# A change to a kernel

A Trainium2 kernel in raw Bass. Each change is traced through the code before it is run; then its result is given, and at the end why.

## The inputs

From the reference program:

~~~python
D_MODEL = 2048
BATCH = 1
SEQ = 256
DEPTH = 1
CHUNK = 64
Q_BLOCK = 128
MIX_WIDTH = D_MODEL
MLA_HEADS = 8
MLA_Q_RANK = 512
MLA_KV_RANK = 256
MLA_NOPE_DIM = 128
MLA_ROPE_DIM = 64
MLA_V_DIM = 128
FOX_HEADS = 8
FOX_HEAD_DIM = 128
D_FF = 5632
MACARON_WEIGHT = 0.5
ROPE_THETA = 10000.0
EPS = 1e-6
N_MOD = 9
FOX_WIDTH = FOX_HEADS * FOX_HEAD_DIM
IN_SIZES = (MLA_Q_RANK, MLA_KV_RANK, MLA_ROPE_DIM, FOX_WIDTH, FOX_WIDTH, FOX_WIDTH, FOX_HEADS)
IN_WIDTH = sum(IN_SIZES)
IN_OFFSETS = tuple(int(v) for v in np.cumsum(IN_SIZES)[:-1])
kernel_name = "hybrid_mla_fox_macaron_adaln_block"
_drawn_inputs = setup_inputs
def setup_inputs(seed: int = 0) -> dict:
    key = jax.random.key(seed)
    ks = jax.random.split(key, 32)
    f32 = jnp.float32
    L, D = DEPTH, D_MODEL
    def w(k, shape, fan_in, mult=1.0):
        return jax.random.normal(k, shape, f32) * (mult * fan_in ** -0.5)
    def gain(k, dim):
        return 1.0 + 0.05 * jax.random.normal(k, (L, dim), f32)
    return {
        "x": jax.random.normal(ks[0], (BATCH, SEQ, D), f32),
        "c": jax.random.normal(ks[1], (BATCH, D), f32),
        "w_ada": w(ks[2], (L, D, N_MOD * D), D, 0.5),
        "b_ada": 0.02 * jax.random.normal(ks[3], (L, N_MOD * D), f32),
        "g_ffn1_pre": gain(ks[4], D),
        "g_ffn1_post": gain(ks[5], D),
        "w1_gate": w(ks[6], (L, D, D_FF), D),
        "w1_up": w(ks[7], (L, D, D_FF), D),
        "w1_down": w(ks[8], (L, D_FF, D), D_FF),
        "g_mix_pre": gain(ks[9], D),
        "g_mix_post": gain(ks[10], D),
        "w_in": w(ks[11], (L, D, IN_WIDTH), D),
        "b_forget": jax.random.uniform(ks[12], (L, FOX_HEADS), f32, 1.0, 4.0),
        "g_q_a": gain(ks[13], MLA_Q_RANK),
        "w_uq": w(ks[14], (L, MLA_Q_RANK, MLA_HEADS * (MLA_NOPE_DIM + MLA_ROPE_DIM)), MLA_Q_RANK),
        "g_kv_a": gain(ks[15], MLA_KV_RANK),
        "w_ukv": w(ks[16], (L, MLA_KV_RANK, MLA_HEADS * (MLA_NOPE_DIM + MLA_V_DIM)), MLA_KV_RANK),
        "w_o": w(ks[17], (L, MIX_WIDTH, D), MIX_WIDTH),
        "g_ffn2_pre": gain(ks[18], D),
        "g_ffn2_post": gain(ks[19], D),
        "w2_gate": w(ks[20], (L, D, D_FF), D),
        "w2_up": w(ks[21], (L, D, D_FF), D),
        "w2_down": w(ks[22], (L, D_FF, D), D_FF),
    }
def setup_inputs(seed=0):
    import zlib
    import numpy as np
    out = dict(_drawn_inputs(seed))
    spreads = {}
    factors = {'g_ffn1_pre': 5.306,
     'g_ffn1_post': 6.992,
     'g_mix_pre': 3.447,
     'g_mix_post': 3.882,
     'g_q_a': 8.0,
     'g_kv_a': 6.447,
     'g_ffn2_pre': 5.647,
     'g_ffn2_post': 8.0}
    for name, (base, spread) in spreads.items():
        noise = np.random.default_rng([zlib.crc32(name.encode()), seed]).standard_normal(out[name].shape)
        drawn = base * np.exp(spread * noise) if base else spread * noise
        out[name] = __import__('jax').numpy.asarray(drawn.astype(out[name].dtype))
    for name, factor in factors.items():
        out[name] = (out[name] * factor).astype(out[name].dtype)
    return out
~~~

## The kernel

This version passes the check below. Parts that the changes do not touch are left out, as marked.

~~~python
from contextlib import ExitStack
import numpy as np
import concourse.bass as bass
from concourse import mybir
F32 = mybir.dt.float32
F32R = mybir.dt.float32r
BF16 = mybir.dt.bfloat16
ALU = mybir.AluOpType
ACT = mybir.ActivationFunctionType
AX_X = mybir.AxisListType.X
P = 128
SEQ = 256
TT = SEQ // P
D = 2048
KD = D // P
FF = 5632
Q_RANK, KV_RANK = 512, 256
NOPE, ROPE, DV = 128, 64, 128
HEADS = 8
# ... lines 20 to 23 left out
NB = 512
FB = FF // NB
DB = D // NB
QK = NOPE + ROPE
MLA_SCALE = float(QK) ** -0.5
FOX_SCALE = float(P) ** -0.5
MASKED = -1e38
C_ID, C_TRI, C_ONE = 0, P, 2 * P
# ... lines 32 to 36 left out
V_ROWS = 246
# ... lines 38 to 40 left out
OPEN = 8
OPEN_FF = OPEN // 2
WOVEN = "WW" + 6 * "AAW" + 4 * "AW" + 16 * "AW" + 16 * "AW" + 4 * "W"
def pattern(n_w, ada_after):
    seq = []
    for u in range(n_w):
        seq.append(("W", u))
        for _ in range(ada_after.count(u)):
            seq.append(("A", sum(k == "A" for k, _ in seq)))
    return seq
def woven(text):
    return [(kind, text[:n].count(kind)) for n, kind in enumerate(text)]
class Block:
    def __init__(self, at, seq, products, slot0=None):
        self.r, self.w, self.a, self.g, self.m = at["r"], at["w"], at["a"], at["g"], at["m"]
        self.seq = seq
        self.nw = sum(k == "W" for k, _ in seq)
        self.na = len(seq) - self.nw
        at["r"] += len(seq)
        at["w"] += self.nw
        self.w_end = at["w"]
        at["a"] += self.na
        at["g"] += products
        self.slot0 = slot0
        assert slot0 is not None or self.na % 8 == 0
        self.sums = [q for q in range(N_MOD * DB) if self.a <= 8 * q + 7 < at["a"]]
        self.slots = [self.slot_of(8 * q - self.a) for q in self.sums]
        at["m"] += bool(self.sums)
    def r_of(self, u):
        return self.r + self.seq.index(("W", u))
    def r_sums(self):
        return self.r + self.seq.index(("A", 8 * self.sums[-1] + 7 - self.a)) + 1
    def quarter(self, u):
        return (self.a + u) // 8, (self.a + u) % 8
    def slot_of(self, u):
        return u // 8 if self.slot0 is None else (self.quarter(u)[0] - self.slot0) % 2
def make_plan():
    at = dict(r=0, w=0, a=0, g=0, m=0)
    pl = {}
    pl["pre"] = [Block(at, woven(WOVEN.count("W") * "W"), 3 * OPEN)]
    at["a"] += 2 * KD * DB // 2
    gu_ada = pattern(16, [4, 5, 7, 8, 10, 11, 13, 14])
    gu = pattern(16, [])
# ... lines 84 to 98 stand in the diff
    pl["down2"] = [Block(at, pattern(22, []), 1) for _ in range(DB)]
    assert at["a"] == 8 * N_MOD * DB
    order = [kind for blocks in sorted(pl.values(), key=lambda v: v[0].r) for b in blocks for kind, _ in b.seq]
    assert len(order) == at["r"]
    tp, owner = {}, []
    def fills(name, n, by):
        tp[name] = len(owner)
# ... lines 106 to 122 left out
def build(nc, A, const, out):
    pl, tp, taken, order = make_plan()
    ctx = ExitStack()
    with ctx:
        def sb(name, shape, dt=F32):
            return ctx.enter_context(nc.sbuf_tensor(name, shape, dt))
        def sem(name):
            return ctx.enter_context(nc.semaphore(name))
        mod = sb("mod", [P, N_MOD * KD])
        a_col = sb("a_col", [P, KD])
        g_col = sb("g_col", [P, KD])
# ... lines 134 to 136 left out
        with nc.sbuf_tensor("raw", [P, RING, 2, NB], F32) as raw:
# ... lines 138 to 143 left out
        acc = sb("acc", [P, 2, NB])
        tmp = sb("tmp", [P, 2, NB])
        h_hi = sb("h_hi", [P, KD, SEQ], F32R)
        h_lo = sb("h_lo", [P, KD, SEQ], F32R)
        with ExitStack() as mix:
            def mx(name, shape, dt=F32):
                return mix.enter_context(nc.sbuf_tensor(name, shape, dt))
# ... lines 151 to 156 left out
            v_mla = mx("v_mla", [P, TT, HEADS * DV])
            qnT = mx("qnT", [P, HEADS, SEQ])
            knT = mx("knT", [P, HEADS, SEQ])
# ... lines 160 to 166 stand in the diff
            start.enter_context(nc.sbuf_tensor("start_gap", [P, 8 * chunk], F32))
            part = [start.enter_context(nc.sbuf_tensor("part0", [P, OPEN_FF, TT, NB], F32))]
            start_raw = start.enter_context(nc.sbuf_tensor("start_raw", [P, START_RING, 2, NB], F32))
            part.append(start.enter_context(nc.sbuf_tensor("part1", [P, OPEN_FF, TT, NB], F32)))
# ... lines 171 to 173 left out
        msk = sb("msk", [P, 3, P], BF16)
        col = sb("col", [P, V_ROWS])
        ms = sb("ms", [P, TT])
        inv_ms = sb("inv_ms", [P, TT])
        newton = sb("newton", [P, TT])
        warm = sb("warm", [P, 1])
# ... lines 180 to 186 stand in the diff
        ident = cst[:, C_ID:C_ID + P]
        tri = cst[:, C_TRI:C_TRI + P]
# ... lines 189 to 195 stand in the diff
            return pair[1 - n % 4 // 2][:, n % 2, :]
        pair = [ctx.enter_context(nc.psum_tensor(f"pair{i}", [P, TT, NB], F32)) for i in range(2)]
        tps = ctx.enter_context(nc.psum_tensor("tps", [P, 2, NB], F32))
        mps = ctx.enter_context(nc.psum_tensor("mps", [P, 2, NB], F32))
        raw_landed = [sem(f"raw_landed{i}") for i in range(RING)]
        small_landed = sem("small_landed")
# ... lines 202 to 207 stand in the diff
        w_used = sem("w_used")
        evac = [sem(f"evac{i}") for i in range(2)]
        t_full = sem("t_full")
        t_taken = {"v": sem("t_taken_v"), "a": sem("t_taken_a")}
        t_hi = sem("t_hi")
# ... lines 213 to 219 stand in the diff
        ms_ready = sem("ms_ready")
        rstd_ready = sem("rstd_ready")
# ... lines 222 to 235 left out
        fz_v = sem("fz_v")
        fz_a = sem("fz_a")
        cum_full = sem("cum_full")
        cum_ready = sem("cum_ready")
        score_full = sem("score_full")
        nbias_ready = sem("nbias_ready")
# ... lines 242 to 260 left out
        n_th = 0
        for k, n in (("mod1", 8), ("hid1", 2 * FB), ("modmix", 8), ("qa", 2), ("kv", 1), ("mod2", 8), ("hid2", 2 * FB)):
# ... lines 263 to 271 stand in the diff
                    return b, w - b.w
        def partial(v):
            return part[v % OPEN // OPEN_FF][:, v % OPEN_FF]
        block = ctx.enter_context(nc.Block())
        @block.sync
        def _(sp):
            ada = A["w_ada"].rearrange("(p j) n -> p j n", j=KD)
            def load(r, src, n=NB, i=0, per=0, per_w=0, more=None):
                if r >= RING:
                    before = r - RING
                    assert not per or order[before:r] == order[before + per:r + per]
                    if order[before] == "W":
                        sp.wait_ge(w_used, plus(order[:before + 1].count("W"), i, per_w))
                    else:
                        sp.wait_ge(raw_used, plus(before + 1, i, per))
                sp.dma_start(raw[:, r % RING, :, 0:n], src).then_inc(raw_landed[r % RING], 16)
                if more is not None:
                    sp.dma_start(raw[:, r % RING, :, n:n + more.shape[2]], more).then_inc(raw_landed[r % RING], 16)
            def stream(b, unit, i=0, per=0, per_w=0, per_q=0):
                for n, (kind, u) in enumerate(b.seq):
                    if kind == "W":
                        src, cols, more = unit(u)
                        load(b.r + n, src, cols, i, per, per_w, more)
                    else:
                        q, j = b.quarter(u)
                        c0, j = plus(q, i, per_q) * NB, 2 * j
                        load(b.r + n, ada[:, j:j + 2, bass.ds(c0, NB)], NB, i, per, per_w)
# ... lines 299 to 316 left out
            for n in range(KD):
                load_start(n)
                if n == 4:
                    for t in range(TT):
                        sp.dma_start(x[:, t, :], A["x"][t * P:(t + 1) * P, :]).then_inc(x_landed, 16)
# ... lines 322 to 328 left out
            for f, gu, down in (("1", "gu1", "down1"), ("2", "gu2", "down2")):
# ... lines 330 to 347 left out
                for b in range(8):
                    if b == 1:
# ... lines 350 to 356 stand in the diff
                def by_head(w, width, heads, c0, c1):
                    v = w.rearrange("(k p) (h e) -> p k h e", p=P, e=width)
                    return lambda u: (v[:, 2 * u:2 * u + 2, heads, c0:c1], heads.stop - heads.start, c1 - c0)
                def load_heads(b, part):
                    for u in range(b.nw):
                        src, heads, width = part(u)
                        r = b.r + u
                        sp.wait_ge(w_used if order[r - RING] == "W" else raw_used,
                                   order[:r - RING + 1].count("W") if order[r - RING] == "W" else r - RING + 1)
                        for k in range(2):
                            sp.dma_start(raw[:, r % RING, k, :].rearrange("p (h e) -> p h e", h=heads),
                                         src[:, k]).then_inc(raw_landed[r % RING], 16)
                four = (slice(0, 4), slice(4, 8))
                load_heads(pl["uq"][0], by_head(A["w_uq"], QK, slice(0, HEADS), NOPE, QK))
                for n, heads in enumerate(four):
                    load_heads(pl["uq"][1 + n], by_head(A["w_uq"], QK, heads, 0, NOPE))
                for n, heads in enumerate(four):
# ... lines 374 to 380 stand in the diff
                for n, b in enumerate(pl["wo"]):
                    stream(b, rows_of_wo(n * NB))
            for n in range(4):
                t, c = n // 2, slice(n % 2 * XB, (n % 2 + 1) * XB)
                sp.wait_ge(x_ready, 4 * 2 + n + 1)
                sp.dma_start(out[t * P:(t + 1) * P, c], x[:, t, c]).then_inc(out_stored, 16)
            sp.wait_ge(out_stored, 16 * 4)
        @block.scalar
        def _(act):
            def hi_unit(b, u, i=0, per=0, per_w=0, n=NB):
# ... lines 391 to 394 left out
                nc.scalar.activation(w_hi[:, w % HI_RING, :, 0:n], raw[:, r % RING, :, 0:n], ACT.Copy).then_inc(hi_ready, 1)
            def square_x(k, n):
# ... lines 397 to 401 left out
                act.drain()
# ... lines 403 to 406 left out
            def normalise(k, tiles=(1,)):
                act.wait_ge(ref_ready, k + 1)
                for h in range(DB):
                    c = slice(h * NB, (h + 1) * NB)
                    for t in tiles:
                        nc.scalar.activation(y[:, t, c], x[:, t, c], ACT.Copy,
                                             scale=rstd[:, t:t + 1]).then_inc(xn_ready_a if t else xn_ready, 1)
# ... lines 414 to 543 left out
            for f, gu, down in (("1", "gu1", "down1"), ("2", "gu2", "down2")):
# ... lines 545 to 552 left out
                for start, count in RUNS[gu]:
                    b, t0 = pl[gu][start], tp["hid" + f] + 2 * (start - 1)
# ... lines 555 to 576 left out
                    break
                win = pl["win"]
# ... lines 579 to 588 stand in the diff
                    act.drain()
                    for t in range(TT):
                        nc.scalar.activation(s[:, t, 0:n], pair[b.g % 2][:, t, 0:n], ACT.Square,
                                             accum_out=ssq[:, t, 0:1]).then_inc(sq_ready, 1)
                for n in range(1, 8):
                    for u in range(8):
# ... lines 595 to 598 left out
                        if (n, u) == (4, 2):
                            act.wait_ge(fz_v, 1)
                            nc.scalar.activation(fz[:, 3], fz[:, 2], ACT.Exp, scale=-1.0).then_inc(fz_a, 1)
# ... lines 602 to 607 stand in the diff
                            elif n == 2:
                                small_squares(win[1], KV_RANK)
                            elif n <= 6:
# ... lines 611 to 617 stand in the diff
                            root(N_QA if n == 1 else N_KV)
                        hi_unit(win[n], u, n=KV_RANK + ROPE + HEADS if n == 1 else NB)
                uq, ukv, wo = pl["uq"], pl["ukv"], pl["wo"]
                def heads_of(dst, n):
                    return lambda t: dst[:, 4 * n + 2 * t:4 * n + 2 * t + 2, :].rearrange("p h t -> p (h t)")
                hi_unit(uq[0], 0)
                hi_unit(uq[0], 1)
                hi_unit(uq[1], 0)
                hi_unit(uq[1], 1)
# ... lines 627 to 639 stand in the diff
                    stage(ukv[2 + n], lambda t: v_mla[:, t, n * NB:(n + 1) * NB])
                for n in range(1, N_ATT + 6):
                    m = n - 6
                    if m >= 0:
                        act.wait_ge(o_full, m + 1)
                        nc.scalar.activation(h_hi[:, (m + HEADS) % N_ATT, :], mps[:, m % 2, 0:SEQ],
# ... lines 646 to 652 stand in the diff
                            act.wait_ge(prob_ready, m - 1)
                        if m >= 4:
                            act.wait_ge(t_full, tp["pt"] + m - 3)
# ... lines 656 to 662 stand in the diff
                    if 0 <= m < N_ATT:
                        act.wait_ge(t_full, tp["pt"] + m + 1)
                        if m >= 2:
                            act.wait_ge(o_full, m - 1)
                        nc.scalar.activation(probT[:, m % 2, :], tps[:, (tp["pt"] + m) % 2, 0:3 * P],
                                             ACT.Copy).then_inc(t_taken["a"], 1)
# ... lines 669 to 681 left out
        def _(dve):
            def lo_unit(b, u, i=0, per=0, per_w=0, n=NB):
                r, w = b.r_of(u), b.w + u
                dve.wait_ge(hi_ready, plus(w + 1, i, per_w))
                nc.vector.tensor_tensor(w_lo[:, r % RING, :, 0:n], raw[:, r % RING, :, 0:n],
                                        w_hi[:, w % HI_RING, :, 0:n], ALU.subtract).then_inc(raw_used, 1)
            def ada_unit(b, n, a, i=0, per=0):
                r, q, (_, j0) = b.r + n, b.slot_of(a), b.quarter(a)
                if j0:
                    dve.drain()
                dve.wait_ge(raw_landed[r % RING], landed(r, i, per))
                for k in range(2):
                    j = 2 * j0 + k
                    total = acc[:, q, :]
                    if k:
                        dve.drain()
                    if j == 0:
                        ins = nc.vector.tensor_scalar(total, raw[:, r % RING, k, :], c_col[:, 1, j:j + 1],
                                                      None, ALU.mult)
                    else:
                        ins = nc.vector.scalar_tensor_tensor(total, raw[:, r % RING, k, :], c_col[:, 1, j:j + 1],
                                                             total, ALU.mult, ALU.add)
                ins.then_inc(raw_used, 1)
# ... lines 705 to 727 left out
            def mod_columns(b, i=0, per_q=0):
                k, c0 = DB * len(b.sums), plus(DB * b.sums[0], i, DB * per_q)
                dve.wait_ge(sum_ready, plus(b.m + 1, i, int(per_q > 0)))
                for j in range(len(b.sums)):
                    nc.vector.tensor_reduce(ada_sum[:, j * DB:(j + 1) * DB],
                                            mps[:, j, :].rearrange("p (c k) -> p c k", c=DB), AX_X, ALU.add)
                dve.drain()
                nc.vector.tensor_tensor(mod[:, bass.ds(c0, k)], ada_sum[:, 0:k], col[:, bass.ds(c0, k)],
                                        ALU.add).then_inc(mod_ready, 1)
# ... lines 737 to 769 left out
            def scale_piece(t0, cp, gain, shift):
                dve.drain()
                dve.wait_ge(t_full, t0 + cp + 1)
                for c in range(2):
                    k, half = 2 * cp + c, slice(c * SEQ, (c + 1) * SEQ)
                    out, bank = tmp[:, cp % 2, half], tps[:, (t0 + cp) % 2, half]
# ... lines 776 to 781 left out
            def modulate(name, shift, b):
                def scale(cp):
# ... lines 784 to 805 left out
            def gain_columns(v, pre):
                nc.vector.scalar_tensor_tensor(a_col[:], mod[:, (v + 1) * KD:(v + 2) * KD], 1.0,
                                               col[:, pre:pre + KD], ALU.add, ALU.mult)
                dve.drain()
# ... lines 810 to 824 stand in the diff
                dve.wait_ge(w_used, plus(b.w_end, i, per_w))
                for t in range(TT):
                    ins = nc.vector.tensor_tensor(s[:, t, :], s[:, t, :], pair[g % 2][:, t, :], ALU.mult)
                ins.then_inc(evac[g % 2], 1)
            def lo_hid(t0, th0, c0, i=0, per_t=0):
                for k in range(2):
                    dve.wait_ge(t_hi, plus(th0 + k + 1, i, per_t))
                    nc.vector.tensor_tensor(hid_lo[:, bass.ds(c0 + 2 * k, 2), :],
                                            tps[:, (t0 + k) % 2, :].rearrange("p (c t) -> p c t", c=2),
                                            hid_hi[:, bass.ds(c0 + 2 * k, 2), :],
                                            ALU.subtract).then_inc(t_taken["v"], 1)
# ... lines 836 to 843 left out
            def branch_end(b, k, gate, gate_fill, following=None):
                for t in range(TT):
# ... lines 846 to 849 left out
                    for h in range(2):
                        c = slice(h * XB, (h + 1) * XB)
                        nc.vector.scalar_tensor_tensor(x[:, t, c], y[:, t, c], rstd[:, of_t], x[:, t, c],
                                                       ALU.mult, ALU.add).then_inc(x_ready, 1)
# ... lines 854 to 856 left out
            dve.wait_ge(c_ready, 1)
# ... lines 858 to 864 stand in the diff
            for n in range(KD):
# ... lines 866 to 872 left out
            def quarter_columns(e):
# ... lines 874 to 877 left out
                dve.drain()
                nc.vector.scalar_tensor_tensor(a_col[:, k], mod[:, KD:2 * KD][:, k], 1.0,
                                               col[:, G_PRE["ffn1"]:G_PRE["ffn1"] + KD][:, k],
                                               ALU.add, ALU.mult).then_inc(gain_ready, 1)
                dve.drain()
            quarter_columns(0)
            for kind, n in woven(WOVEN):
# ... lines 885 to 887 left out
                turn, place = divmod(n, 2 * OPEN)
# ... lines 889 to 902 left out
            for f, gu, down in (("1", "gu1", "down1"), ("2", "gu2", "down2")):
                first, th = pl[gu][0], TH["hid" + f]
                pre_v = 0 if f == "1" else 6
                if f == "2":
                    power(N_XM, D, 2)
                    normalise_tile0(N_XM)
                    dve.drain()
# ... lines 910 to 920 left out
                        run(b, {4: last_block, 7: last_hidden}, i, len(b.seq), 16)
# ... lines 922 to 929 stand in the diff
                if f == "1":
                    mod_columns(last)
                lo_hid(tp["hidlast" + f], th + 2 * (FB - 1), 4 * (FB - 1))
# ... lines 933 to 945 left out
                win = pl["win"]
# ... lines 947 to 958 left out
                def take_kv():
                    b = win[1]
                    bank = pair[b.g % 2]
# ... lines 962 to 992 left out
                def before_unit(n, u):
                    if u == 3 and win[n - 1].sums:
                        mod_columns(win[n - 1])
                    if u == 2 and n >= 4:
                        if n == 4:
                            dve.wait_ge(t_full, tp["kpe"] + 1)
# ... lines 999 to 1024 left out
                    if (n, u) == (3, 5):
                        rotate(kpe[:, 0, :, 0:half], kpe[:, 0, :, half:ROPE], kpe[:, 1, :, 0:half], kpe[:, 1, :, half:ROPE],
                               cos, sin, [P, TT, half])
                        dve.drain()
                        nc.vector.tensor_copy(kpe[:, 1, :, ROPE:], kpe[:, 1, :, 0:ROPE]).then_inc(rot_ready, 1)
                    if (n, u) == (3, 6):
# ... lines 1031 to 1046 stand in the diff
                lo_unit(uq[0], 0)
                mod_columns(win[7])
                lo_unit(uq[0], 1)
# ... lines 1050 to 1059 left out
                dve.wait_ge(evac[uq[0].g % 2], uq[0].g // 2 + 1)
# ... lines 1061 to 1066 left out
                for n in range(N_ATT + 6):
                    if n < N_ATT:
                        bank = score_bank(n)
                        dve.wait_ge(score_full, n + 1)
                        if n >= 2:
# ... lines 1072 to 1082 stand in the diff
                        nc.vector.reciprocal(rinv[:, m % 2, :], rsum[:, m % 2, :])
                        dve.drain()
                        for t in range(TT):
                            k0, k1 = (0, P) if t == 0 else (P, 3 * P)
                            ins = nc.vector.tensor_scalar(prob[:, m % 4, k0:k1], prob[:, m % 4, k0:k1],
                                                          rinv[:, m % 2, t:t + 1], None, ALU.mult)
# ... lines 1089 to 1115 stand in the diff
        @block.tensor
        def _(pe):
            def tile_products(b, u, t, lhs_hi, lhs_lo, k0, g, first, last, n=NB, added=False):
# ... lines 1119 to 1160 left out
            def fill_free(n):
                if n >= 2:
                    who, count = taken[n - 2]
                    pe.wait_ge(t_taken[who], count)
            def transposes(n, parts, free=True):
                if free:
                    fill_free(n)
                for k, src in enumerate(parts):
                    rows = src.shape[1]
                    ins = nc.tensor.transpose(tps[0:rows, n % 2, k * P:(k + 1) * P], src, ident)
                ins.then_inc(t_full, 1)
# ... lines 1172 to 1183 left out
            def start_columns(e):
                pe.wait_ge(start_used, KD * (e + 1))
# ... lines 1186 to 1195 left out
            def sum_columns(b, i=0, per=0, per_m=0):
                pe.wait_ge(raw_used, plus(b.r_sums(), i, per))
                if per_m or b.m:
                    pe.wait_ge(mod_ready, plus(b.m, i, per_m))
                for k in range(DB * len(b.sums)):
# ... lines 1201 to 1212 stand in the diff
                        ahead(u)
                    g = b.g + u // 8
# ... lines 1215 to 1224 left out
            nc.tensor.transpose(mps[:, 1, P:V_ROWS], y[0:rest, 0, P:2 * P], cst[0:rest, 0:rest]).then_inc(cols_full, 1)
            turn_x(tp["mod1"], XN["ffn1"], 0)
            pe.wait_ge(setup, 1)
            pe.wait_ge(start_used, KD - 3)
# ... lines 1229 to 1232 left out
            for v in range(4 * OPEN):
# ... lines 1234 to 1238 left out
                for half in range(2):
                    b, u = start_weight(2 * v + half)
                    if at == 0:
                        pe.wait_ge(h_ready, HR["ffn1"] + 2 * turn + half + 1)
# ... lines 1243 to 1252 left out
            for f, gu, down in (("1", "gu1", "down1"), ("2", "gu2", "down2")):
                first, t0 = pl[gu][0], tp["hid" + f]
# ... lines 1255 to 1258 left out
                pe.wait_ge(t_taken["a"], taken[t0 - 1][1])
                for start, count in RUNS[gu]:
                    before, b, at = pl[gu][start - 1], pl[gu][start], 2 * (start - 1)
                    with pe.Fori(0, count) as i:
                        def turn_last():
                            pe.wait_ge(evac[(before.g + 1) % 2], (before.g + 1) // 2 + 1 + i)
                            pe.wait_ge(t_taken["v"], by_v + at + i * 2)
                            turn_s(t0 + at, False)
                        gate_up(b, i, len(b.seq), 16, 1, after=turn_last)
# ... lines 1268 to 1275 stand in the diff
                for n, b in enumerate(pl[down]):
                    bank_free(b.g)
# ... lines 1278 to 1287 left out
                win = pl["win"]
                for n, b in enumerate(win):
                    bank_free(b.g)
                    for u in range(8):
                        if n == 0:
                            turn_ahead(tp["modmix"], XN["mix"], u)
                            pe.wait_ge(h_ready, HR["mix"] + u + 1)
                        unit(b, u, h_hi, h_lo, 2 * u, b.g, u == 0, u == 7,
                             n=KV_RANK + ROPE + HEADS if n == 1 else NB)
                        if n and u == (7 if n <= 3 else 5):
# ... lines 1298 to 1309 left out
                                transposes(tp["kpe"], [kpe[:, 1, t, :] for t in range(TT)])
                            if 3 <= n <= 6:
# ... lines 1312 to 1321 stand in the diff
                uq, ukv, wo = pl["uq"], pl["ukv"], pl["wo"]
                pe.wait_ge(h_ready, HR["kv"] + 1)
# ... lines 1324 to 1336 left out
                pe.wait_ge(rot_ready, 1 + TT)
# ... lines 1338 to 1344 stand in the diff
                    bank = score_bank(n)
                    if n >= 4:
                        pe.wait_ge(exp_ready, n - 3)
                    for t in range(TT):
                        q = slice(t * P, (t + 1) * P)
                        keys = slice(0, (t + 1) * P)
                        o = bank[:, P * t:P * t + (t + 1) * P]
                        diagonal = bank[:, P * t + t * P:P * t + (t + 1) * P]
# ... lines 1353 to 1359 stand in the diff
                            nc.tensor.matmul(diagonal, msk[:, 0, :], msk[:, 2, :], start=False, stop=False)
                            ins = nc.tensor.matmul(o, qrT[:, h // 2, q], krT[:, h % 2, keys], start=False, stop=True)
                    ins.then_inc(score_full, 1)
                def outputs(m):
# ... lines 1364 to 1375 left out
                    nc.tensor.matmul(o[:, P:SEQ], v[1], pt[:, 2 * P:3 * P], start=False, stop=True).then_inc(o_full, 1)
                wo = pl["wo"]
# ... lines 1378 to 1381 left out
                for n in range(N_ATT + 5):
# ... lines 1383 to 1395 left out
                    if n > N_ATT:
                        if n == N_ATT + 1:
# ... lines 1398 to 1404 stand in the diff
                    for u in range(0 if n else 4, 8 if n < DB - 1 else 4):
                        if n == 0:
                            pe.wait_ge(o_ready, HEADS + 2 * (u - 4) + 2)
# ... lines 1408 to 1415 stand in the diff
    j = np.arange(P)
# ... lines 1417 to 1426 left out
    for at, f in ((C_COS, np.cos), (C_SIN, np.sin)):
        v = f(ang.astype(np.float32)).astype(np.float32).reshape(TT, P, half)
        cst[:, at:at + TT * half] = v.transpose(1, 0, 2).reshape(P, TT * half)
    sel = np.zeros((P, HEADS, P), np.float32)
# ... lines 1431 to 1433 left out
def kernel(**inputs):
# ... lines 1435 to 1442 left out
    A = {}
    for name in _NAMES:
        a = np.asarray(inputs[name])
        A[name] = given(name, a if name == "c" else a.reshape(a.shape[1:]))
    rows = lambda names: np.concatenate([np.asarray(inputs[n]).reshape(-1, P) for n in names])
    cst, masks, sel = constants()
    const = {
# ... lines 1450 to 1459 left out
~~~

## The check

Each version is built for the chip and then run in the instruction-level simulator with its race detector on. The run must end, and the outputs must be finite and agree with the reference within bounds. A version can fail by a data race, a semaphore race, a deadlock, NaN or inf, wrong values, a read of memory that it has not written, or a refusal by the build. The simulator fills memory that was never written with NaN and refuses most reads of bytes that still belong to an earlier tile. The race detector takes semaphore waits and drains, with what follows from them, as order. Queue order serves between TensorE's matmuls and transposes, except in the row-tile case below; on another engine it does not order a compute instruction's write after an earlier compute instruction's read, whatever the distance. It also counts as data races, when nothing orders them, two engines on one PSUM bank and 32-partition quadrant, reads included; two matmuls from different row tiles of one tiling mode into one bank and quadrant; and two Pool instructions in which different Q7 cores both read or both write the same 16 partitions, the cores being counted from each operand's start partition. A wait on an engine's compute instruction covers its earlier compute instructions. Most reads of SBUF or PSUM bytes last written under another tensor's name are refused, padding included.

## Change 1, to the kernel above

~~~diff
--- before.py
+++ after.py
@@ -84,15 +84,17 @@
     gu_ada0 = pattern(16, list(range(8, 16)))
     open_q = at["a"] // 8
     pl["gu1"] = [Block(at, woven(text), 2, open_q) for text in ("WWAWAW", "WWAWAW", "WWAWWA", "WWAWAW")]
-    pl["gu1"] += [Block(at, gu_ada, 2) for b in range(OPEN_FF, FB)]
+    pl["gu1"] += [Block(at, gu_ada, 2) for b in range(OPEN_FF, FB - 2)]
+    more_q = at["a"] // 8
+    gu_more = [1, 3, 4, 5, 7, 8, 9, 11, 12, 13, 14, 15]
+    pl["gu1"] += [Block(at, pattern(16, gu_more), 2, more_q) for b in range(2)]
     pl["down1"] = [Block(at, pattern(22, list(range(4, 20))), 1) for n in range(DB)]
     win_q = at["a"] // 8
     win_ada = [[6, 7]] + 4 * [[1, 3, 5, 6, 7]] + 3 * [[1, 3, 4, 5, 6, 7]]
     pl["win"] = [Block(at, pattern(8, after), 1, win_q) for after in win_ada]
     pl["uq"] = [Block(at, pattern(2, []), 1) for _ in range(3)]
     pl["ukv"] = [Block(at, pattern(1, []), 1) for _ in range(4)]
-    pl["att"] = [Block(at, woven(8 * "A"), 0)]
-    wo_q = at["a"] // 8 - 1
+    wo_q = at["a"] // 8
     pl["wo"] = [Block(at, pattern(8, after), 1, wo_q)
                 for after in ([5, 6, 7, 7], [1, 3, 4, 5, 6, 7], [1, 3, 4, 5, 6, 7], [])]
     pl["gu2"] = [Block(at, gu_ada0 if b == 0 else gu_ada if b < 4 else gu, 2) for b in range(FB)]
@@ -160,7 +162,9 @@
             qrT = mx("qrT", [P, HEADS // 2, SEQ])
             krT = mx("krT", [P, 2, SEQ])
             sel = mx("sel", [P, HEADS, P])
-            cumT = mx("cumT", [P, SEQ])
+            sel_b = mx("sel_b", [P, HEADS, P], BF16)
+            lf = mx("lf", [P, TT, P])
+            cumT = mx("cumT", [P, SEQ], BF16)
         chunk = SEQ
         with ExitStack() as start:
             start_acc = start.enter_context(nc.sbuf_tensor("start_acc", [P, 2, 2, NB], F32))
@@ -180,7 +184,6 @@
         rstd = sb("rstd", [P, TT])
         kpe = sb("kpe", [P, 2, TT, 2 * ROPE])
         fz = sb("fz", [P, 5, TT, HEADS])
-        nmax = sb("nmax", [P, 2, TT])
         nbias = sb("nbias", [P, 2, TT])
         rsum = sb("rsum", [P, 2, TT])
         rinv = sb("rinv", [P, 2, TT])
@@ -189,7 +192,7 @@
         ones = cst[:, C_ONE:C_ONE + P]
         gate_mix = v_mla[:, :, :].rearrange("p t n -> p (t n)")
         q_rope = y[:, :, D - HEADS * ROPE:D]
-        gate_diag, gate_ffn = y[:, 0, :], y[:, 1, :]
+        gate_ffn = y[:, 1, :]
         prob = y[:, 0, 0:4 * 3 * P].rearrange("p (n k) -> p n k", n=4)
         probT = y[:, 1, 0:2 * 3 * P].rearrange("p (n k) -> p n k", n=2)
         def score_bank(n):
@@ -202,6 +205,7 @@
         x_landed = sem("x_landed")
         c_landed = sem("c_landed")
         sel_landed = sem("sel_landed")
+        sel_ready = sem("sel_ready")
         out_stored = sem("out_stored")
         hi_ready = sem("hi_ready")
         raw_used = sem("raw_used")
@@ -213,7 +217,7 @@
         h_ready = sem("h_ready")
         sum_ready = sem("sum_ready")
         mod_ready = sem("mod_ready")
-        dg_ready = sem("dg_ready")
+        gate_ready = sem("gate_ready")
         half_used = sem("half_used")
         sq_ready = sem("sq_ready")
         xsq_ready = sem("xsq_ready")
@@ -263,9 +267,9 @@
             TH[k] = n_th
             n_th += n
         XB = D // 2
-        DG = {"ffn1": 0, "mix": 4, "ffn2": 8}
+        GATE = {"ffn1": 0, "mix": 1, "ffn2": 2}
         N_ATT = 2 * HEADS
-        RUNS = {"gu1": ((OPEN_FF, FB - OPEN_FF),), "gu2": ((1, 1), (2, 2), (4, 1), (5, FB - 5))}
+        RUNS = {"gu1": ((OPEN_FF, FB - 2 - OPEN_FF), (FB - 2, 1), (FB - 1, 1)), "gu2": ((1, 1), (2, 2), (4, 1), (5, FB - 5))}
         def start_weight(w):
             for b in pl["pre"] + pl["gu1"]:
                 if w < b.w_end:
@@ -350,7 +354,10 @@
                         v = unit_of(w_in, kvn, kv0)
                         stream(pl["win"][1], lambda u: (v(u)[0], kvn, lg[:, 2 * u:2 * u + 2, IN_WIDTH - HEADS:IN_WIDTH]))
                         sp.wait_ge(w_used, pl["down1"][-1].w_end)
-                        sp.dma_start(sel[:], const["sel"].rearrange("k (h p) -> k h p", h=HEADS)).then_inc(sel_landed, 16)
+                        rows = const["sel"].rearrange("k (h p) -> k h p", h=HEADS)
+                        for part in range(4):
+                            src = rows[0:32] if part < 3 else rows[96:128]
+                            sp.dma_start(sel[part * 32:(part + 1) * 32], src).then_inc(sel_landed, 16)
                     else:
                         at = 0 if b == 0 else Q_RANK + kvn + (b - 2) * NB
                         stream(pl["win"][b], unit_of(w_in, NB, at))
@@ -374,7 +381,6 @@
                     load_heads(pl["ukv"][n], by_head(A["w_ukv"], NOPE + DV, heads, 0, NOPE))
                 for n, heads in enumerate(four):
                     load_heads(pl["ukv"][2 + n], by_head(A["w_ukv"], NOPE + DV, heads, NOPE, NOPE + DV))
-                stream(pl["att"][0], None)
                 def rows_of_wo(at):
                     rows = unit_of(A["w_o"], NB, at)
                     return lambda u: rows((u + 4) % 8)
@@ -579,10 +585,10 @@
                 branch_end(pl[down][-1], k_y, 1, N_X1, win[0])
                 normalise(N_X1)
                 modulate("modmix", HR["mix"], 3, win[0])
-                def stage(b, dst):
+                def stage(b, dst, scale=1.0):
                     act.wait_ge(w_used, b.w_end)
                     for t in range(TT):
-                        ins = nc.scalar.activation(dst(t), pair[b.g % 2][:, t, :], ACT.Copy)
+                        ins = nc.scalar.activation(dst(t), pair[b.g % 2][:, t, :], ACT.Copy, scale=scale)
                     ins.then_inc(evac[b.g % 2], 1)
                 def small_squares(b, n):
                     act.wait_ge(w_used, b.w_end)
@@ -602,6 +608,9 @@
                         if (n, u) == (5, 1):
                             act.wait_ge(fz_v, 2)
                             nc.scalar.activation(fz[:, 4], fz[:, 3], ACT.Ln).then_inc(fz_a, 1)
+                        if (n, u) == (6, 1):
+                            act.wait_ge(sel_landed, 16 * 4)
+                            nc.scalar.activation(sel_b[:], sel[:], ACT.Copy, scale=-FOX_SCALE).then_inc(sel_ready, 1)
                         if u == 4:
                             if n == 1:
                                 small_squares(win[0], Q_RANK)
@@ -611,7 +620,7 @@
                                 act.drain()
                                 if n > 3:
                                     act.wait_ge(t_full, tp["fqk"] + 2 * (n - 3))
-                                stage(win[n - 1], lambda t: s[:, t, :])
+                                stage(win[n - 1], lambda t: s[:, t, :], -FOX_SCALE if n <= 4 else 1.0)
                             else:
                                 stage(win[6], lambda t: fv[:, t, 0:NB])
                         if u == 6 and n <= 2:
@@ -627,13 +636,13 @@
                 stage(win[7], lambda t: fv[:, t, NB:2 * NB])
                 hi_unit(uq[2], 0)
                 hi_unit(uq[2], 1)
-                stage(uq[0], lambda t: q_rope[:, t, :])
+                stage(uq[0], lambda t: q_rope[:, t, :], -MLA_SCALE)
                 hi_unit(ukv[0], 0)
                 hi_unit(ukv[1], 0)
-                stage(uq[1], heads_of(qnT, 0))
+                stage(uq[1], heads_of(qnT, 0), -MLA_SCALE)
                 hi_unit(ukv[2], 0)
                 hi_unit(ukv[3], 0)
-                stage(uq[2], heads_of(qnT, 1))
+                stage(uq[2], heads_of(qnT, 1), -MLA_SCALE)
                 for n in range(2):
                     stage(ukv[n], heads_of(knT, n))
                 for n in range(2):
@@ -646,7 +655,6 @@
                                              ACT.Copy).then_inc(ohi_ready, 1)
                     m = n - 1
                     if m < N_ATT:
-                        scale = FOX_SCALE if m < HEADS else MLA_SCALE
                         bank = score_bank(m)
                         act.wait_ge(nbias_ready, m + 1)
                         if m >= 2:
@@ -656,7 +664,7 @@
                         for t in range(TT):
                             k0, k1 = (0, P) if t == 0 else (P, 3 * P)
                             ins = nc.scalar.activation(prob[:, m % 4, k0:k1], bank[:, k0:k1], ACT.Exp,
-                                                       bias=nbias[:, m % 2, t:t + 1], scale=scale,
+                                                       bias=nbias[:, m % 2, t:t + 1], scale=-1.0,
                                                        accum_out=rsum[:, m % 2, t:t + 1])
                         ins.then_inc(exp_ready, 1)
                     m = n - 4
@@ -810,15 +818,7 @@
                 return mod[:, v * KD:(v + 1) * KD]
             def gate_columns(v, post, weight):
                 nc.vector.scalar_tensor_tensor(g_col[:], mod[:, v * KD:(v + 1) * KD], weight,
-                                               col[:, post:post + KD], ALU.mult, ALU.mult)
-                dve.drain()
-            def diagonals(j, place, free=None):
-                if free is not None:
-                    dve.wait_ge(t_full, free + 1)
-                for k in range(4):
-                    ins = nc.vector.tensor_scalar(place[:, k * P:(k + 1) * P], ident,
-                                                  g_col[:, 4 * j + k:4 * j + k + 1], None, ALU.mult)
-                ins.then_inc(dg_ready, 1)
+                                               col[:, post:post + KD], ALU.mult, ALU.mult).then_inc(gate_ready, 1)
             def hidden(b, i=0, per_w=0, per_g=0):
                 g = b.g + 1
                 dve.wait_ge(evac[b.g % 2], plus(b.g // 2 + 1, i, per_g))
@@ -858,7 +858,8 @@
             def small_tiles():
                 dve.wait_ge(small_landed, SMALL)
                 nc.vector.tensor_copy(msk[:, 0, :], ident)
-                nc.vector.tensor_copy(msk[:, 1:3, :], y[:, 0, 2 * P:4 * P].rearrange("p (m q) -> p m q", m=2))
+                nc.vector.tensor_scalar(msk[:, 1:3, :], y[:, 0, 2 * P:4 * P].rearrange("p (m q) -> p m q", m=2),
+                                        -1.0, None, ALU.mult)
                 dve.wait_ge(cols_full, 1)
                 nc.vector.tensor_copy(col[:], mps[:, 1, 0:V_ROWS]).then_inc(setup, 1)
                 dve.wait_ge(setup, 1)
@@ -922,8 +923,6 @@
                 b0, last = pl[down][0], pl[gu][-1]
                 dve.drain()
                 gate_columns(pre_v + 2, G_POST["ffn" + f], 0.5)
-                for j in range(DB):
-                    diagonals(j, gate_diag[:, j * NB:(j + 1) * NB])
                 lo_unit(b0, 0)
                 lo_unit(b0, 1)
                 hidden(last)
@@ -1031,16 +1030,30 @@
                         nc.vector.memset(krT[ROPE:P, 0, :], 0.0)
                         nc.vector.memset(krT[0:ROPE, 1, :], 0.0)
                         nc.vector.memset(cumT[:], 0.0)
+                        nc.vector.memset(lf[:], 0.0)
                     if (n, u) == (4, 5):
                         dve.wait_ge(fz_a, 1)
                         nc.vector.tensor_scalar(fz[:, 3], fz[:, 3], 1.0, None, ALU.add).then_inc(fz_v, 1)
                     if (n, u) == (5, 4):
                         dve.wait_ge(fz_a, 2)
-                        nc.vector.scalar_tensor_tensor(fz[:, 4], fz[:, 1], 0.0, fz[:, 4], ALU.min,
-                                                       ALU.subtract).then_inc(fz_v, 1)
+                        for part in range(3):
+                            ins = nc.vector.scalar_tensor_tensor(lf[:, :, part * 32:part * 32 + HEADS], fz[:, 1], 0.0,
+                                                                 fz[:, 4], ALU.min, ALU.subtract)
+                        ins.then_inc(fz_v, 1)
                     if (n, u) == (6, 3):
                         dve.wait_ge(cum_full, 1)
-                        nc.vector.tensor_copy(cumT[0:HEADS, :], mps[0:HEADS, 1, 0:SEQ]).then_inc(cum_ready, 1)
+                        whole, left = tmp[:, 0, 0:SEQ], tmp[:, 0, SEQ:2 * SEQ]
+                        nc.vector.tensor_copy(whole, mps[:, 1, 0:SEQ])
+                        dve.drain()
+                        nc.vector.tensor_copy(cumT[:], whole)
+                        dve.drain()
+                        nc.vector.tensor_tensor(left, whole, cumT[:], ALU.subtract)
+                        dve.drain()
+                        nc.vector.tensor_copy(cumT[32:64, :], left[32:64, :])
+                        nc.vector.tensor_copy(cumT[64:96, :], left[64:96, :])
+                        dve.drain()
+                        nc.vector.tensor_tensor(cumT[64:96, :], left[64:96, :], cumT[64:96, :],
+                                                ALU.subtract).then_inc(cum_ready, 1)
                 for n in range(1, 8):
                     run(win[n], n=KV_RANK + ROPE + HEADS if n == 1 else NB, before=lambda u: before_unit(n, u))
                 uq, ukv, wo = pl["uq"], pl["ukv"], pl["wo"]
@@ -1072,11 +1085,8 @@
                             dve.wait_ge(exp_ready, n - 1)
                         for t in range(TT):
                             k0, k1 = (0, P) if t == 0 else (P, 3 * P)
-                            nc.vector.tensor_reduce(nmax[:, n % 2, t:t + 1], bank[:, k0:k1], AX_X, ALU.max)
-                        dve.drain()
-                        nc.vector.tensor_scalar(nbias[:, n % 2, :], nmax[:, n % 2, :],
-                                                -(FOX_SCALE if n < HEADS else MLA_SCALE), None,
-                                                ALU.mult).then_inc(nbias_ready, 1)
+                            ins = nc.vector.tensor_reduce(nbias[:, n % 2, t:t + 1], bank[:, k0:k1], AX_X, ALU.min)
+                        ins.then_inc(nbias_ready, 1)
                     m = n - 2
                     if 0 <= m < N_ATT:
                         dve.wait_ge(exp_ready, m + 1)
@@ -1089,27 +1099,20 @@
                         ins.then_inc(prob_ready, 1)
                     if n == N_ATT + 2:
                         gate_columns(5, G_POST["mix"], 1.0)
-                        diagonals(0, tmp[:, 0, :])
-                        diagonals(1, tmp[:, 1, :])
                     m = n - 6
                     if 0 <= m < N_ATT:
                         o = (m + HEADS) % N_ATT
                         dve.wait_ge(ohi_ready, m + 1)
                         nc.vector.tensor_tensor(h_lo[:, o, :], mps[:, m % 2, 0:SEQ], h_hi[:, o, :],
                                                 ALU.subtract).then_inc(o_ready, 1)
-                    if n < N_ATT and n % 2:
-                        ada_unit(pl["att"][0], n // 2, n // 2)
                     if 0 <= n - N_ATT < 4:
                         lo_unit(wo[0], n - N_ATT)
                 lo_unit(wo[0], 4)
-                diagonals(2, tmp[:, 0, :], tp["gatemix"])
-                diagonals(3, tmp[:, 1, :], tp["gatemix"] + 1)
                 for n, b in enumerate(wo):
                     tasks = {}
                     if n:
-                        ada = pl["att"][0] if n == 1 else wo[n - 1]
-                        if ada.sums:
-                            tasks[3] = lambda ada=ada: mod_columns(ada)
+                        if wo[n - 1].sums:
+                            tasks[3] = lambda ada=wo[n - 1]: mod_columns(ada)
                         tasks[4] = lambda n=n: evac_y(wo[n - 1], N_YM, n - 1, gate_mix, tp["gatemix"] + n - 1)
                     run(b, tasks, start=5 if n == 0 else 0)
                 branch_end(wo[-1], N_YM, gate_mix, tp["gatemix"] + DB - 1, pl["gu2"][0])
@@ -1201,12 +1204,10 @@
                     c = slice((k % 4) * P, (k % 4 + 1) * P)
                     ins = nc.tensor.transpose(mps[:, k // 4, c], acc[:, b.slots[k // 4], c], ident)
                 ins.then_inc(sum_ready, 1)
-            def gate_rows(t0, dg0, places):
+            def gate_rows(name, t0):
+                pe.wait_ge(gate_ready, GATE[name] + 1)
                 for j in range(DB):
-                    pe.wait_ge(dg_ready, dg0 + j + 1)
-                    fill_free(t0 + j)
-                    nc.tensor.matmul(tps[:, (t0 + j) % 2, :], ones, places[j],
-                                     start=True, stop=True).then_inc(t_full, 1)
+                    transposes(t0 + j, [g_col[:, k:k + 1].to_broadcast([P, P]) for k in range(4 * j, 4 * j + 4)])
             def gate_up(b, i=0, per=0, per_w=0, per_g=0, ready=None, after=None, ahead=None):
                 for u in range(16):
                     if ahead is not None:
@@ -1268,8 +1269,7 @@
                         if b.sums:
                             sum_columns(b, i, len(b.seq), 1)
                 last = pl[gu][-1]
-                dg0 = DG["ffn" + f]
-                gate_rows(tp["gate" + f], dg0, [gate_diag[:, j * NB:(j + 1) * NB] for j in range(DB)])
+                gate_rows("ffn" + f, tp["gate" + f])
                 pe.wait_ge(evac[(last.g + 1) % 2], (last.g + 1) // 2 + 1)
                 turn_s(tp["hidlast" + f])
                 who, count = taken[tp["hidlast" + f] + 1]
@@ -1312,10 +1312,9 @@
                                 turn_s(tp["fqk"] + 2 * (n - 3))
                             if n == 5:
                                 pe.wait_ge(fz_v, 3)
-                                lf = [fz[:, 4, t, :] for t in range(TT)]
-                                nc.tensor.matmul(mps[0:HEADS, 1, 0:P], lf[0], tri, start=True, stop=True)
-                                nc.tensor.matmul(mps[0:HEADS, 1, P:SEQ], lf[0], ones, start=True, stop=False)
-                                nc.tensor.matmul(mps[0:HEADS, 1, P:SEQ], lf[1], tri, start=False,
+                                nc.tensor.matmul(mps[:, 1, 0:P], lf[:, 0, :], tri, start=True, stop=True)
+                                nc.tensor.matmul(mps[:, 1, P:SEQ], lf[:, 0, :], ones, start=True, stop=False)
+                                nc.tensor.matmul(mps[:, 1, P:SEQ], lf[:, 1, :], tri, start=False,
                                                  stop=True).then_inc(cum_full, 1)
                     if b.sums:
                         sum_columns(b)
@@ -1338,7 +1337,7 @@
                 for k in range(2):
                     transposes(tp["qr"] + k, [q_rope[:, t, c * P:(c + 1) * P] for c in (2 * k, 2 * k + 1) for t in range(TT)])
                 pe.wait_ge(evac[ukv[2].g % 2], ukv[2].g // 2 + 1)
-                pe.wait_ge(sel_landed, 16)
+                pe.wait_ge(sel_ready, 1)
                 pe.wait_ge(cum_ready, 1)
                 pe.wait_ge(mod_ready, pl["win"][-1].m + 1)
                 def scores(n):
@@ -1353,7 +1352,7 @@
                         if n < HEADS:
                             nc.tensor.matmul(o, fqk[:, n, q], fqk[:, HEADS + n, keys], start=True, stop=False)
                             nc.tensor.matmul(diagonal, msk[:, 0, :], msk[:, 1, :], start=False, stop=False)
-                            ins = nc.tensor.matmul(o, sel[:, n, :], cumT[:, keys], start=False, stop=True)
+                            ins = nc.tensor.matmul(o, sel_b[:, n, :], cumT[:, keys], start=False, stop=True)
                         else:
                             h = n - HEADS
                             nc.tensor.matmul(o, qnT[:, h, q], knT[:, h, keys], start=True, stop=False)
@@ -1398,7 +1397,7 @@
                             bank_free(wo[0].g)
                             pe.wait_ge(exp_ready, N_ATT - 2)
                         wo_unit(wo[0], n - N_ATT - 1)
-                gate_rows(tp["gatemix"], DG["mix"], [tmp[:, j % 2, :] for j in range(DB)])
+                gate_rows("mix", tp["gatemix"])
                 for n, b in enumerate(wo):
                     if n:
                         bank_free(b.g)
@@ -1408,8 +1407,8 @@
                         wo_unit(b, u)
                     if n == DB - 1:
                         skewed_units(b, h_hi, h_lo, rows_of_wo)
-                    if n == 0 or b.sums:
-                        sum_columns(b if n else pl["att"][0])
+                    if b.sums:
+                        sum_columns(b)
 _NAMES = ["x", "c", "w_ada", "b_ada", "w1_gate", "w1_up", "w1_down", "w_in", "b_forget", "w_uq", "w_ukv", "w_o",
           "w2_gate", "w2_up", "w2_down"]
 def constants():
~~~

### Trace

1. The diff in order.
- make_plan: `gu1` blocks 9 and 10 get 12 A units each with `more_q`. `att` is gone and `wo_q` moves.
- Buffers: `sel_b`, `lf` and a BF16 `cumT` are added. `nmax` and `gate_diag` go.
- Semaphores: `sel_ready` and `gate_ready` are added, `dg_ready` goes. `RUNS["gu1"]` is split in three.
- Sync: `sel` comes in four DMAs of 32 partitions, and the `att` stream goes.
- Scalar: `stage` takes a scale, `sel_b` is made, and Exp uses scale -1.0.
- Vector: gates without diagonals, negated masks, three-way `lf`, split `cumT`, a min reduce straight into `nbias`.
- Tensor: gates by broadcast transposes into `tps`, the cumulative sum over all partitions of `mps` bank 1, bf16 `sel_b`/`cumT` matmuls.

2. A units. `pre` ends at 2*16*4/2 = 64. Four woven blocks of 2 reach 72. Blocks 4 to 8 give 5*8 = 40, so 112 and `more_q` = 14. Blocks 9 and 10 reach 136. `down1` adds 64 for 200. `win` adds 2+20+18 = 40 for 240. `wo` adds 4+6+6 for 256, and four `gu2` blocks of 8 give 288 = 8*36. The assert closes the count.

3. Slots of `acc` at the tail. `win_q` = 25, so quarter 29 is in slot 0. `wo_q` = 30 puts quarter 30 in slot 0 and 31 in slot 1. Can quarter 30 overwrite what the TensorE still reads of 29? `mod_columns(win[7])` waits on `sum_ready` between `lo_unit(uq[0], 0)` and `lo_unit(uq[0], 1)`, long before `wo`. Quarter 30 is summed after `wo[1]`; its wait is task 3 of `wo[2]`, before `gu2[0]` uses slot 0. That closes.

4. Slots in `gu1`. Blocks 4 to 8 have `slot0` None, so `slot_of(u)` = u//8 = 0: quarter 13 of block 8 (units 104 to 111) lies in `acc[:, 0]`. Block 9 starts at unit 112 with slot0 = 14, so quarter 14 gets (14-14)%2 = 0, again `acc[:, 0]`. Quarter 15 begins in block 9 at its ninth A, slot 1. Block 10 finishes 15 in slot 1 and does quarter 16 in slot 0, so its slots are [1, 0].

5. Block 9 to block 10: the first four A units of block 10 follow W1, W3, W4 and W5 and go to slot 1. The fifth follows W7 and opens slot 0. `{4: last_block, 7: last_hidden}` places the previous block's work at W4. If `mod_columns` sits there (its body is left out), quarter 14's transposes are ordered before quarter 16 starts. No problem is shown at this boundary.

6. Block 8 to block 9: what orders the first write of quarter 14 after the TensorE's reads of quarter 13? The TensorE does block 8's 16 units in `gate_up`, and only then, under `if b.sums:`, `sum_columns`. That transposes `acc[:, b.slots[k // 4], c]` with slot 0 for k = 0..3 and increments `sum_ready`. On the Vector side `gu_more` = [1, 3, ...] puts block 9's first A straight after W1, at position 2. There j0 = 0, so `ada_unit` issues no drain before its first write and waits only `raw_landed[r % RING]`. For j == 0 it writes `total` = `acc[:, 0, :]` with `tensor_scalar`.

7. Could another wait carry the order? `lo_unit` for W0 and W1 of block 9 waits `hi_ready`. The Scalar engine makes those halves in a ring of `HI_RING` (value left out) `w_hi` slots. With two or more slots, the reuse wait for W1 reaches at most W15 of block 8. W15's products come before `sum_columns` in the TensorE program, so completing them says nothing about the transposes. Only W0 of block 9 being used would cover them, which would need a ring of one.

8. The DMA side: the load at block 9 position 2 waits for the entry RING places before it. For any ring over two that entry lies in block 8, W15 at the latest. The increments of `raw_used` come from the Vector engine itself. A wait on `w_used` at `w_end` of block 8 also precedes the sum. So the printed chain has no edge from block 8's transposes to this write.

9. The old patterns bear on this. `gu_ada` has its first A after W4, behind the task at 4; `gu_ada0` starts at 8 and `down1` at 4. The `win` blocks that start at 1 alternate slots: quarter 25 is completed by the first A of `win[2]`, and the next A uses slot 1. Block 9 combines the early start with an unchanged slot. A `mod_columns` at task 4 comes after the A units following W1 and W3.

10. The remaining places: gates. `g_col[:, k:k + 1].to_broadcast([P, P])` transposed gives row f, column p = g[p], the row that ones times a diagonal gave. Four transposes fill one `tps` bank, with `fill_free` and one `t_full` as before. `gate_ready` is raised by the write to `g_col`, and the waits are 1, 2 and 3. This closes.

11. Scores. Query scales are negative for `win[2]` and `win[3]` (n = 3, 4) and for all `uq` blocks, keys stay at 1.0. Negated masks give large positive entries, the min excludes them, and exp(-bank + min) is the softmax numerator. `nbias[:, n % 2]` is rewritten after `dve.wait_ge(exp_ready, n - 1)`, which covers exp n-2. The removed drain leaves the one after `reciprocal`, which orders the `rinv` reuse two trips later. This closes.

12. Cumulative sum. `lf` is zeroed at (3, 6) and filled at columns 0, 32 and 64. `cumT` gets high, middle and low parts on partitions 0-31, 32-63 and 64-95, with drains between dependent operations. Rows 96-127 come out zero from the zero `lf` columns. `sel` lands by `sel_landed` 64 and `sel_b` by `sel_ready` 1. The second start in `mps` bank 1 clears written-bits only, as the Trainium skill's PSUM page states, and the first group has finished. The sel constants' fill lines are left out. This closes as far as printed.

13. Weighing: one fault is found, the Vector write to `acc[:, 0]` in `gu1` block 9 against the TensorE transposes of quarter 13. It is met before attention, and the detector goes by semaphore order whatever the timing. The residual doubt is the unseen body of the run loop and the ring sizes. The forecast is a data race on `acc`.

Verdict before the run: it fails with a data race (chance of passing: 10 in 100).

### Result

The version failed with a data race.

~~~text
RaceCondition: Single-core race (core 0)
WRITE(acc) without proper synchronization with prior op READ(acc) which is PE instruction #1915, but this WRITE is only synchronized with PE instructions through #1890.
Prior Instruction I-8685 :  PE Matmult wait:S[mod_ready]>=R[PE_tmp_8682] out=[dt.float32@mps_set:[[1024, 128], [1, 128]]] in=[dt.float32@cst_set:[[512, 128], [1, 128]], dt.float32@acc_set:[[1024, 128], [1, 128]]] start_tensor_calc=True stop_tensor_calc=True is_transpose=True tile_size=(128, 128) tile_position=(0, 0) 
Current Instruction I-4888 : DVE TensorScalarPtr wait:S[raw_landed2]>=400 out=[dt.float32@acc_set:[[1024, 128], [1, 512]]] in=[dt.float32@raw_set+2048:[[8192, 128], [1, 512]], dt.float32@c_col_set+16:[[32, 128], [1, 1]]] op0=AluOpType.mult reverse0=False op1=AluOpType.bypass reverse1=False apply_transpose=False is_tensor_scalar_addr=False is_scalar_tensor_tensor=False is_tensor_tensor_scan=False negate_second_output=False 
~~~

## Trying a fix

Step 6 found it. The write is the DVE multiply for j == 0: `c_col_set+16` is `c_col[:, 1, 0]`, and it waits only `raw_landed2` >= 400. The read is PE transpose #1915, while the write's order reaches only #1890. Starting `more_q` one lower moves quarter 14 to slot 1.

~~~diff
--- before.py
+++ after.py
@@ -86,5 +86,5 @@
     pl["gu1"] = [Block(at, woven(text), 2, open_q) for text in ("WWAWAW", "WWAWAW", "WWAWWA", "WWAWAW")]
     pl["gu1"] += [Block(at, gu_ada, 2) for b in range(OPEN_FF, FB - 2)]
-    more_q = at["a"] // 8
+    more_q = at["a"] // 8 - 1
     gu_more = [1, 3, 4, 5, 7, 8, 9, 11, 12, 13, 14, 15]
     pl["gu1"] += [Block(at, pattern(16, gu_more), 2, more_q) for b in range(2)]
~~~

Quarters 14, 15 and 16 take slots 1, 0 and 1. Slot 0 opens after W12 of block 9 and slot 1 reopens after W7 of block 10, both likely behind the previous block's `mod_columns` at 4. `down1` starts after `mod_columns(last)`. No count or space changes, and `slots` follows the same base. The risk is a second fault later, in the rewritten cumulative sum, scores or gates, which this race hid. Chance of passing: 80 in 100.

The patched version passed the check.

The run confirms that the patched kernel builds, ends within bounds and raises no race in the simulator; it was not run on a chip. The patch cures the fault by separating the slots, and adds no wait. It gives up nothing of the change: blocks 9 and 10 keep 12 units each in the same places. The pass shows that the reopened slots are ordered for the check; that the task at 4 gives this order stays likely, since the body of `run` is left out.

## Why change 1 failed

The rule, from the Trainium skill's architecture page: unordered access by two engines to the same memory is a real hazard, so a chip could transpose overwritten sums (not run). A fresh quarter may open a slot only once the TensorE's read of the quarter before it there is waited for. In the earlier kernel the first A of each of these blocks followed W4, likely behind the task at 4 (body left out).

The trace in hindsight. The forecast of the trace was right, and step 6 decided it. Steps 7 and 8 left `HI_RING` and `RING` open. The message gives 8192 elements per partition for `raw_set`, so `RING` is 8, and the load at r = 194 waits for r = 186, which is W12 of block 8. Steps 5 and 9 rest on the left-out body of `run`, and step 12 on the left-out `sel` lines. The patched version keeps the scores, gates and cumulative sum as the change wrote them and passes, which settles the doubt that step 12 left, for the check.

To carry over. When a change moves accumulation units or their slots, find for each fresh quarter, wherever in a block it opens, the last read of the quarter before it in that slot, and find what orders the first write after that read.
